# A change to a kernel

A Trainium2 kernel in Tile. Each change is traced through the code before it is run; then its result is given, and at the end why.

## The inputs

From the reference program:

~~~python
D_MODEL = 1024
BATCH = 1
SEQ = 512
DEPTH = 1
DEC_BATCH = 1
DEC_SEQ = 64
PAST_LEN = 512
CHUNK = 64
D_A = D_MODEL
D_B = D_MODEL
CONV_A_WIDTH = 3
CONV_B_WIDTH = 31
D_FF = 2816
D_IN = 3 * D_A + 2 * D_B + 2 * D_MODEL
EPS = 1e-6
kernel_name = "hybrid_streaming_conv_encoder_step"
_drawn_inputs = setup_inputs
def setup_inputs(seed: int = 0) -> dict:
    key = jax.random.key(seed)
    k = jax.random.split(key, 24)
    f32 = jnp.float32
    def nrm(kk, shape, scale):
        return jax.random.normal(kk, shape, f32) * scale
    def gain(kk, shape):
        return 1.0 + 0.02 * jax.random.normal(kk, shape, f32)
    L = DEPTH
    return {
        "x_prompt": nrm(k[0], (BATCH, SEQ, D_MODEL), 1.0),
        "x_sample": nrm(k[1], (DEC_BATCH, DEC_SEQ, D_MODEL), 1.0),
        "cache_conv_a": nrm(k[2], (L, DEC_BATCH, CONV_A_WIDTH - 1, D_A), 1.0),
        "cache_conv_b": nrm(k[3], (L, DEC_BATCH, CONV_B_WIDTH - 1, D_B), 1.0),
        "ffn1_norm": gain(k[4], (L, D_MODEL)),
        "ffn1_w_gate_up": nrm(k[5], (L, D_MODEL, 2 * D_FF), D_MODEL ** -0.5),
        "ffn1_w_down": nrm(k[6], (L, D_FF, D_MODEL), D_FF ** -0.5),
        "mix_norm": gain(k[7], (L, D_MODEL)),
        "w_in": nrm(k[8], (L, D_MODEL, D_IN), D_MODEL ** -0.5),
        "conv_a_w": nrm(k[9], (L, CONV_A_WIDTH, D_A), CONV_A_WIDTH ** -0.5),
        "conv_b_w": nrm(k[10], (L, CONV_B_WIDTH, D_B), CONV_B_WIDTH ** -0.5),
        "conv_b_bias": nrm(k[11], (L, D_B), 0.02),
        "conv_b_ln_g": gain(k[12], (L, D_B)),
        "conv_b_ln_b": nrm(k[13], (L, D_B), 0.02),
        "w_a_out": nrm(k[14], (L, D_A, D_MODEL), D_A ** -0.5),
        "w_b_out": nrm(k[15], (L, D_B, D_MODEL), D_B ** -0.5),
        "w_out": nrm(k[16], (L, D_MODEL, D_MODEL), D_MODEL ** -0.5),
        "ffn2_norm": gain(k[17], (L, D_MODEL)),
        "ffn2_w_gate_up": nrm(k[18], (L, D_MODEL, 2 * D_FF), D_MODEL ** -0.5),
        "ffn2_w_down": nrm(k[19], (L, D_FF, D_MODEL), D_FF ** -0.5),
        "final_norm": gain(k[20], (D_MODEL,)),
    }
def setup_inputs(seed=0):
    import zlib
    import numpy as np
    out = dict(_drawn_inputs(seed))
    spreads = {}
    factors = {'ffn1_norm': 4.79,
     'conv_b_bias': 5.01,
     'conv_b_ln_g': 46.387,
     'conv_b_ln_b': 45.075,
     'ffn2_norm': 8.0,
     'final_norm': 8.704,
     'cache_conv_a': 5.662}
    for name, (base, spread) in spreads.items():
        noise = np.random.default_rng([zlib.crc32(name.encode()), seed]).standard_normal(out[name].shape)
        drawn = base * np.exp(spread * noise) if base else spread * noise
        out[name] = __import__('jax').numpy.asarray(drawn.astype(out[name].dtype))
    for name, factor in factors.items():
        out[name] = (out[name] * factor).astype(out[name].dtype)
    return out
~~~

## The kernel

This version passes the check below.

~~~python
from contextlib import ExitStack, contextmanager
import concourse.bass as bass
import concourse.tile as tile
from concourse import mybir
from concourse._compat import with_exitstack
F32 = mybir.dt.float32
F32R = mybir.dt.float32r
I32 = mybir.dt.int32
AF = mybir.ActivationFunctionType
ALU = mybir.AluOpType
P = 128
D = 1024
KT = D // P
DFF = 2816
FT = DFF // P
SEQ = 512
DSEQ = 64
T = SEQ + DSEQ
H = T // 2
EPS = 1e-6
WA, WB = 3, 31
HA, HB = WA - 1, WB - 1
LA = HA + SEQ + HA + DSEQ
LB = HB + SEQ + HB + DSEQ
R_N1, R_NM, R_N2, R_NF = 0, 1, 2, 3
R_CA = 4
R_CB = R_CA + WA
R_BIAS = R_CB + WB
R_LG, R_LB = R_BIAS + 1, R_BIAS + 2
R_HA = R_LB + 1
R_HB = R_HA + HA
NPAR = R_HB + HB
NHIST = 2 * HB + 2 * HA
GROUPS = (range(0, FT // 2), range(FT // 2, FT))
LATE = range(4, KT)
@with_exitstack
def tile_encoder_step(
    ctx: ExitStack,
    tc: tile.TileContext,
    x, params, ffn1_gu, ffn1_dn, w_in, w_a_out, w_b_out, w_out, ffn2_gu, ffn2_dn,
    y, hist,
):
    nc = tc.nc
    cpool = ctx.enter_context(tc.tile_pool(name="cpool", bufs=1))
    wraw = ctx.enter_context(tc.tile_pool(name="wraw", bufs=3))
    wsp = ctx.enter_context(tc.tile_pool(name="wsp", bufs=3))
    act = ctx.enter_context(tc.tile_pool(name="act", bufs=49))
    tmp = ctx.enter_context(tc.tile_pool(name="tmp", bufs=3))
    rpool = ctx.enter_context(tc.tile_pool(name="rpool", bufs=1))
    mmps = ctx.enter_context(tc.tile_pool(name="mmps", bufs=3, space=bass.MemoryType.PSUM))
    auxps = ctx.enter_context(tc.tile_pool(name="auxps", bufs=2, space=bass.MemoryType.PSUM))
    uid = [0]
    def nm(s):
        uid[0] += 1
        return f"{s}_{uid[0]}"
    def atile(dt=F32, n=T):
        return act.tile([P, LB], dt, tag="act", name=nm("act"))[:, :n]
    def ttile():
        return tmp.tile([P, T], F32, tag="tmp", name=nm("tmp"))
    def psum2():
        return mmps.tile([P, 2, 512], F32, tag="mm", name=nm("mm"))
    def halves(ap):
        return ap.rearrange("p (s n) -> p s n", s=2)
    def half(ap, s):
        return ap[:, s * H : (s + 1) * H]
    @contextmanager
    def background():
        at = tc.cur_priority
        tc.cur_priority = at + 1_000_000
        yield
        tc.cur_priority = at
    ones = cpool.tile([P, P], F32, tag="ones", name="ones")
    nc.gpsimd.memset(ones, 1.0)
    prm = cpool.tile([P, KT, NPAR], F32, tag="prm", name="prm")
    nc.scalar.dma_start(prm, params.rearrange("p (j r) -> p j r", j=KT))
    hst = cpool.tile([P, KT, NHIST], F32, tag="hst", name="hst")
    X = [cpool.tile([P, T], F32, tag=f"x{j}", name=f"x{j}") for j in range(KT)]
    def par(j, r, n=1):
        return prm[:, j, r : r + n]
    class Stream:
        def __init__(self, ahead):
            self.src, self.ready, self.ahead, self.done = [], {}, ahead, 0
        def add(self, w, row0, k, col0, eng="dve", kept=False):
            ap = w[0, row0 : row0 + k * P, col0 : col0 + P].rearrange("(k p) n -> p k n", p=P)
            self.src.append((ap, k, eng, kept))
            return len(self.src) - 1
        def prep(self):
            n = self.done
            self.done += 1
            ap, k, eng, kept = self.src[n]
            raw = wraw.tile([P, KT, P], F32, tag="raw", name=nm("raw"))[:, :k, :]
            nc.sync.dma_start(raw, ap)
            if kept:
                hi, lo = (atile(F32R, k * P).rearrange("p (k n) -> p k n", n=P) for _ in range(2))
            else:
                hi, lo = (
                    wsp.tile([P, KT, P], F32R, tag=t, name=nm(t))[:, :k, :] for t in ("whi", "wlo")
                )
            nc.scalar.copy(hi, raw)
            e = nc.gpsimd if eng == "pool" else nc.vector
            e.tensor_tensor(lo, raw, hi.bitcast(F32), op=ALU.subtract)
            self.ready[n] = (hi, lo)
        def get(self, n):
            while self.done < min(len(self.src), n + 1 + self.ahead):
                self.prep()
            return self.ready.pop(n)
    ws = Stream(2)
    plan = {}
    def plan_tile(name, w, row0, ks, col0, **how):
        plan[name] = []
        for k in ks:
            plan[name].append(ws.add(w, row0, k, col0, **how))
            row0 += k * P
    FIRST = [("f1", "g", 0), ("f1", "u", 0), ("f1", "g", 1)]
    def gu_col(part, i):
        return i * P + (DFF if part == "u" else 0)
    def plan_ffn(f, gu, dn):
        for g, grp in enumerate(GROUPS):
            for i in grp:
                for part in "gu":
                    if (f, part, i) not in plan:
                        plan_tile((f, part, i), gu, 0, (KT,), gu_col(part, i))
            for j in range(KT):
                kept = f == "f2" and g == 1 and j in LATE
                plan_tile(
                    (f, "d", g, j), dn, grp[0] * P, (4, 4, 3) if kept else (6, 5), j * P, kept=kept
                )
    for name in FIRST:
        plan[name] = []
    for c in range(2):
        for name in FIRST:
            plan[name].append(ws.add(ffn1_gu, c * 4 * P, 4, gu_col(*name[1:]), kept=True))
    plan_ffn("f1", ffn1_gu, ffn1_dn)
    for j in range(KT):
        for b in (4, 3):
            plan_tile(("p", b, j), w_in, 0, (KT,), b * D + j * P)
    for j in range(KT):
        for b in (1, 2, 0):
            plan_tile(("p", b, j), w_in, 0, (KT,), b * D + j * P, eng="pool")
    for j in range(KT):
        plan_tile(("p", 5, j), w_in, 0, (KT,), 5 * D + j * P, eng="pool")
        plan_tile(("ya", j), w_a_out, 0, (KT,), j * P, eng="pool")
    for j in range(KT):
        plan_tile(("p", 6, j), w_in, 0, (KT,), 6 * D + j * P, eng="pool")
    for j in range(KT):
        plan_tile(("yb", j), w_b_out, 0, (KT,), j * P)
    for j in range(KT):
        plan_tile(("o", j), w_out, 0, (KT,), j * P)
    plan_ffn("f2", ffn2_gu, ffn2_dn)
    def mm(ps, w, kk, xs, first, last, parts=(0, 1)):
        (whi, wlo), (xh, xl) = w, xs
        for n, (a, b) in enumerate(((whi, xh), (whi, xl), (wlo, xh))):
            for s in parts:
                nc.tensor.matmul(
                    ps[:, s, :H], a[:, kk, :], half(b, s),
                    start=first and n == 0, stop=last and n == 2,
                )
    def chunks(name):
        got = []
        for n in plan[name]:
            w = ws.get(n)
            got += [(w, kk) for kk in range(ws.src[n][1])]
        return got
    early = {}
    def product(name, xs):
        if name in early:
            return early.pop(name)[:, :, :H]
        ps = psum2()
        k = 0
        for n in plan[name]:
            w = ws.get(n)
            for kk in range(ws.src[n][1]):
                mm(ps, w, kk, xs[k], k == 0, k == len(xs) - 1)
                k += 1
        return ps[:, :, :H]
    def split(v):
        hi, lo = atile(F32R), atile(F32R)
        nc.scalar.copy(hi, v)
        nc.vector.tensor_tensor(lo, v, hi.bitcast(F32), op=ALU.subtract)
        return hi, lo
    def split_scaled(v, g):
        hi, lo = atile(F32R), atile(F32R)
        nc.scalar.activation(hi, v, AF.Copy, scale=g)
        nc.vector.scalar_tensor_tensor(lo, v, g, hi.bitcast(F32), op0=ALU.mult, op1=ALU.subtract)
        return hi, lo
    class Sum:
        def __init__(self):
            self.acc = rpool.tile([P, T], F32, tag="acc", name=nm("acc"), bufs=2)
            self.n, self.last = 0, None
        def out(self):
            self.n += 1
            if self.n == 1:
                return self.acc
            self.last = ttile()
            return self.last
        def add(self, e):
            if 1 < self.n < KT:
                e.tensor_tensor(self.acc, self.acc, self.last, op=ALU.add)
        def square(self, v, e=None):
            nc.scalar.activation(self.out(), v, AF.Square)
            self.add(e or nc.gpsimd)
        def total(self, s):
            p = auxps.tile([P, 512], F32, tag="aux", name=nm("aux"))[:, :H]
            nc.tensor.matmul(p, ones, half(self.acc, s), start=True, stop=False)
            nc.tensor.matmul(p, ones, half(self.last, s), start=False, stop=True)
            return p
    def rsqrt(out, a, scr):
        nc.vector.tensor_scalar(
            out.bitcast(I32), a.bitcast(I32), -0.5, 1597463007.0, op0=ALU.mult, op1=ALU.add
        )
        for _ in range(3):
            nc.vector.scalar_tensor_tensor(scr, out, -0.5, out, op0=ALU.mult, op1=ALU.mult)
            nc.vector.tensor_tensor(scr, scr, a, op=ALU.mult)
            nc.vector.scalar_tensor_tensor(out, scr, 1.5, out, op0=ALU.add, op1=ALU.mult)
    def rstd(total, parts=(0, 1)):
        a = rpool.tile([P, T], F32, tag="ra", name=nm("ra"))
        r = rpool.tile([P, T], F32, tag="r", name=nm("r"), bufs=2)
        for s in parts:
            nc.vector.tensor_scalar(
                half(a, s), total.total(s), 1.0 / D, EPS, op0=ALU.mult, op1=ALU.add
            )
        span = slice(parts[0] * H, (parts[-1] + 1) * H)
        rsqrt(r[:, span], a[:, span], ttile()[:, span])
        return r
    ss = Sum()
    xg = []
    for j in range(KT):
        nc.sync.dma_start(X[j], x[j * P : (j + 1) * P, :])
        if j < 2 * len(FIRST):
            ws.prep()
        xg.append(split_scaled(X[j], par(j, R_N1)))
    for j in range(KT):
        ss.square(X[j])
    first = {name: psum2() for name in FIRST}
    firstw = {name: [ws.ready.pop(n) for n in plan[name]] for name in FIRST}
    for k in range(KT):
        for name in FIRST:
            mm(first[name], firstw[name][k // 4], k % 4, xg[k], k == 0, k == KT - 1)
    early.update(first)
    def update(j, ps):
        nc.vector.scalar_tensor_tensor(halves(X[j]), ps, 0.5, halves(X[j]), op0=ALU.mult, op1=ALU.add)
    def ffn(f, xg, sums, finish):
        R = None
        for g, grp in enumerate(GROUPS):
            hs = []
            for i in grp:
                t = ttile()
                ps = product((f, "g", i), xg)
                if R is None:
                    R = rstd(sums)
                nc.vector.tensor_tensor(halves(t), ps, halves(R), op=ALU.mult)
                nc.scalar.activation(t, t, AF.Silu)
                nc.gpsimd.tensor_tensor(t, t, R, op=ALU.mult)
                ps = product((f, "u", i), xg)
                nc.vector.tensor_tensor(halves(t), ps, halves(t), op=ALU.mult)
                hs.append(split(t))
            if g == 0:
                for j in range(KT):
                    update(j, product((f, "d", g, j), hs))
            else:
                finish(hs)
    def finish1(hs):
        for j in range(KT):
            update(j, product(("f1", "d", 1, j), hs))
            nxg.append(split_scaled(X[j], par(j, R_NM)))
            nss.square(X[j])
    nss, nxg = Sum(), []
    ffn("f1", xg, ss, finish1)
    ss, xg = nss, nxg
    def gated(name, xs, t, dst, h):
        ps = product(name, xs)
        for d0, s, n0, n in ((h, 0, 0, H), (h + H, 1, 0, SEQ - H), (2 * h + SEQ, 1, SEQ - H, DSEQ)):
            nc.vector.tensor_tensor(
                dst[:, d0 : d0 + n], ps[:, s, n0 : n0 + n], t[:, s * H + n0 : s * H + n0 + n],
                op=ALU.mult,
            )
    def history(dst, h, j, r_h, col):
        nc.gpsimd.memset(dst[:, :h], 0.0)
        nc.gpsimd.tensor_copy(dst[:, h + SEQ : 2 * h + SEQ], par(j, r_h, h))
    def keep_history(src, h, length, j, col):
        nc.gpsimd.tensor_copy(hst[:, j, col : col + h], src[:, SEQ : SEQ + h])
        nc.gpsimd.tensor_copy(hst[:, j, col + h : col + 2 * h], src[:, length - h : length])
    lnsum = Sum()
    R = None
    C = []
    for j in range(KT):
        t = ttile()
        ps = product(("p", 4, j), xg)
        if R is None:
            R = rstd(ss)
        nc.vector.tensor_tensor(halves(t), ps, halves(R), op=ALU.mult)
        nc.scalar.activation(t, t, AF.Sigmoid)
        nc.gpsimd.tensor_tensor(t, t, R, op=ALU.mult)
        G = atile(F32, LB)
        history(G, HB, j, R_HB, 0)
        gated(("p", 3, j), xg, t, G, HB)
        keep_history(G, HB, LB, j, 0)
        with background():
            N = LB - HB
            w = atile(F32, N)
            nc.vector.tensor_scalar(
                w, G[:, 0:N], par(j, R_CB), par(j, R_BIAS), op0=ALU.mult, op1=ALU.add
            )
            for k in range(1, WB - 1):
                nc.vector.scalar_tensor_tensor(
                    w, G[:, k : k + N], par(j, R_CB + k), w, op0=ALU.mult, op1=ALU.add
                )
            k = WB - 1
            c = atile()
            for o, i, n in ((0, 0, SEQ), (SEQ, HB + SEQ, DSEQ)):
                nc.vector.scalar_tensor_tensor(
                    c[:, o : o + n], G[:, i + k : i + k + n], par(j, R_CB + k), w[:, i : i + n],
                    op0=ALU.mult, op1=ALU.add,
                )
            nc.gpsimd.tensor_copy(lnsum.out(), c)
            lnsum.add(nc.gpsimd)
        C.append(c)
    AB = []
    for j in range(KT):
        t = ttile()
        ps = product(("p", 1, j), xg)
        nc.vector.tensor_tensor(halves(t), ps, halves(R), op=ALU.mult)
        nc.gpsimd.tensor_tensor(t, t, R, op=ALU.mult)
        G = atile(F32, LA)
        history(G, HA, j, R_HA, 2 * HB)
        gated(("p", 2, j), xg, t, G, HA)
        keep_history(G, HA, LA, j, 2 * HB)
        N = LA - HA
        w = atile(F32, N)
        nc.scalar.activation(w, G[:, 0:N], AF.Copy, scale=par(j, R_CA))
        for k in range(1, WA):
            nc.vector.scalar_tensor_tensor(
                w, G[:, k : k + N], par(j, R_CA + k), w, op0=ALU.mult, op1=ALU.add
            )
        a = ttile()
        for o, i, n in ((0, 0, SEQ), (SEQ, HA + SEQ, DSEQ)):
            nc.gpsimd.tensor_tensor(a[:, o : o + n], w[:, i : i + n], R[:, o : o + n], op=ALU.mult)
        ps = product(("p", 0, j), xg)
        nc.vector.tensor_tensor(halves(a), ps, halves(a), op=ALU.mult)
        AB.append(split(a))
    nc.scalar.dma_start(hist.rearrange("(j p) n -> p j n", p=P), hst)
    M = []
    for j in range(KT):
        t = ttile()
        ps = product(("p", 5, j), xg)
        nc.vector.tensor_tensor(halves(t), ps, halves(R), op=ALU.mult)
        nc.scalar.activation(t, t, AF.Sigmoid)
        ps = product(("ya", j), AB)
        m = atile()
        nc.vector.tensor_tensor(halves(m), ps, halves(t), op=ALU.mult)
        M.append(m)
    SGB = []
    for j in range(KT):
        sg = atile()
        ps = product(("p", 6, j), xg)
        nc.vector.tensor_tensor(halves(sg), ps, halves(R), op=ALU.mult)
        nc.scalar.activation(sg, sg, AF.Sigmoid)
        SGB.append(sg)
    mu = rpool.tile([P, T], F32, tag="ra", name="mu")
    for s in range(2):
        nc.scalar.mul(half(mu, s), lnsum.total(s), 1.0 / D)
    var = Sum()
    for j in range(KT):
        nc.vector.tensor_tensor(C[j], C[j], mu, op=ALU.subtract)
        var.square(C[j], nc.vector if j % 2 else nc.gpsimd)
    RL = rstd(var)
    BA = []
    for j in range(KT):
        nc.vector.tensor_tensor(C[j], C[j], RL, op=ALU.mult)
        t = ttile()
        nc.scalar.activation(t, C[j], AF.Sigmoid, scale=par(j, R_LG), bias=par(j, R_LB))
        nc.vector.tensor_scalar(C[j], C[j], par(j, R_LG), par(j, R_LB), op0=ALU.mult, op1=ALU.add)
        nc.vector.tensor_tensor(t, t, C[j], op=ALU.mult)
        BA.append(split(t))
    MS = []
    for j in range(KT):
        ps = product(("yb", j), BA)
        nc.vector.tensor_tensor(halves(SGB[j]), ps, halves(SGB[j]), op=ALU.mult)
        nc.vector.tensor_tensor(M[j], M[j], SGB[j], op=ALU.add)
        MS.append(split(M[j]))
    ss = Sum()
    xg = []
    for j in range(KT):
        ps = product(("o", j), MS)
        nc.vector.tensor_tensor(halves(X[j]), ps, halves(X[j]), op=ALU.add)
        xg.append(split_scaled(X[j], par(j, R_N2)))
        ss.square(X[j])
    def finish2(hs):
        fsum = Sum()
        for j in range(LATE[0]):
            update(j, product(("f2", "d", 1, j), hs))
            fsum.square(X[j])
        late = {}
        ydst = y.rearrange("(q a p) t -> q p a t", a=2, p=P)
        for s in range(2):
            fsum.n = LATE[0]
            for j in LATE:
                if s == 0:
                    late[j] = chunks(("f2", "d", 1, j))
                ps = psum2()
                for k, (w, kk) in enumerate(late[j]):
                    mm(ps, w, kk, hs[k], k == 0, k == len(hs) - 1, parts=(s,))
                xj = half(X[j], s)
                nc.vector.scalar_tensor_tensor(xj, ps[:, s, :H], 0.5, xj, op0=ALU.mult, op1=ALU.add)
                sq = half(fsum.out(), s)
                nc.scalar.activation(sq, xj, AF.Square)
                if j < KT - 1:
                    nc.gpsimd.tensor_tensor(half(fsum.acc, s), half(fsum.acc, s), sq, op=ALU.add)
            ys = []
            for q in range(KT // 2):
                yt = atile()
                for a in range(2):
                    nc.scalar.activation(
                        half(yt, a), half(X[2 * q + a], s), AF.Copy, scale=par(2 * q + a, R_NF)
                    )
                ys.append(yt)
            RF = half(rstd(fsum, (s,)), s)
            for q, yt in enumerate(ys):
                e = nc.gpsimd if q == 1 else nc.vector
                for a in range(2):
                    e.tensor_tensor(half(yt, a), half(yt, a), RF, op=ALU.mult)
                d = nc.scalar if q % 2 else nc.sync
                d.dma_start(ydst[q, :, :, s * H : (s + 1) * H], halves(yt))
    ffn("f2", xg, ss, finish2)
_WEIGHTS = [
    'ffn1_w_gate_up', 'ffn1_w_down', 'w_in', 'w_a_out', 'w_b_out', 'w_out', 'ffn2_w_gate_up',
    'ffn2_w_down',
]
def kernel(**inputs):
    import numpy as _np
    import concourse.bacc as _bacc
    import concourse.tile as _tile
    from concourse import mybir as _mybir
    from concourse.bass_utils import run_bass_kernel_spmd as _run
    def rows(name):
        return _np.asarray(inputs[name]).reshape(-1, D)
    x = _np.ascontiguousarray(_np.concatenate([rows('x_prompt'), rows('x_sample')]).T)
    params = _np.concatenate([rows(n) for n in (
        'ffn1_norm', 'mix_norm', 'ffn2_norm', 'final_norm', 'conv_a_w', 'conv_b_w', 'conv_b_bias',
        'conv_b_ln_g', 'conv_b_ln_b', 'cache_conv_a', 'cache_conv_b')])
    params = _np.ascontiguousarray(
        params.reshape(NPAR, KT, P).transpose(2, 1, 0)).reshape(P, KT * NPAR)
    nc = _bacc.Bacc("TRN2", target_bir_lowering=False, num_devices=1)
    arrays, args = {}, []
    given = {'x': x, 'params': params}
    given.update((n, _np.ascontiguousarray(inputs[n])) for n in _WEIGHTS)
    for name, a in given.items():
        arrays[f"in_{name}_dram"] = a
        args.append(nc.dram_tensor(f"in_{name}_dram", a.shape, _mybir.dt.from_np(a.dtype), kind="ExternalInput").ap())
    for name, shape in (("y", (D, T)), ("hist", (D, NHIST))):
        args.append(nc.dram_tensor(f"out_{name}_dram", shape, F32, kind="ExternalOutput").ap())
    with _tile.TileContext(nc) as tc:
        tile_encoder_step(tc, *args)
    r = _run(nc, [arrays], core_ids=[0]).results[0]
    y = _np.ascontiguousarray(r["out_y_dram"].T)
    hist = _np.ascontiguousarray(r["out_hist_dram"].T)[None, None]
    b, a = 2 * HB, 2 * HB + HA
    return (
        y[None, :SEQ], y[None, SEQ:],
        hist[:, :, b:a], hist[:, :, :HB], hist[:, :, a:], hist[:, :, HB:b],
    )
~~~

## The check

Each version is built for the chip and then run in the instruction-level simulator with its race detector on. The run must end, and the outputs must be finite and agree with the reference within bounds. A version can fail by a data race, a semaphore race, a deadlock, NaN or inf, wrong values, a read of memory that it has not written, or a refusal by the build. The simulator fills memory that was never written with NaN and refuses most reads of bytes that still belong to an earlier tile. Tile gives a tile its slot at its first write; tiles of one tag take their slots in the order in which the code first writes them, while other ready work may be reordered; a deadlock over slots is found when the kernel is built.

## Change 1, to the kernel above

~~~diff
--- before.py
+++ after.py
@@ -44,7 +44,8 @@
     cpool = ctx.enter_context(tc.tile_pool(name="cpool", bufs=1))
     wraw = ctx.enter_context(tc.tile_pool(name="wraw", bufs=3))
     wsp = ctx.enter_context(tc.tile_pool(name="wsp", bufs=3))
-    act = ctx.enter_context(tc.tile_pool(name="act", bufs=49))
+    act = ctx.enter_context(tc.tile_pool(name="act", bufs=38))
+    conv = ctx.enter_context(tc.tile_pool(name="conv", bufs=KT))
     tmp = ctx.enter_context(tc.tile_pool(name="tmp", bufs=3))
     rpool = ctx.enter_context(tc.tile_pool(name="rpool", bufs=1))
     mmps = ctx.enter_context(tc.tile_pool(name="mmps", bufs=3, space=bass.MemoryType.PSUM))
@@ -55,6 +56,8 @@
         return f"{s}_{uid[0]}"
     def atile(dt=F32, n=T):
         return act.tile([P, LB], dt, tag="act", name=nm("act"))[:, :n]
+    def ctile():
+        return conv.tile([P, T], F32, tag="c", name=nm("c"))
     def ttile():
         return tmp.tile([P, T], F32, tag="tmp", name=nm("tmp"))
     def psum2():
@@ -199,6 +202,14 @@
         def square(self, v, e=None):
             nc.scalar.activation(self.out(), v, AF.Square)
             self.add(e or nc.gpsimd)
+        def plain(self, v):
+            self.n += 1
+            if self.n == 1:
+                nc.gpsimd.tensor_copy(self.acc, v)
+            elif self.n < KT:
+                nc.gpsimd.tensor_tensor(self.acc, self.acc, v, op=ALU.add)
+            else:
+                self.last = v
         def total(self, s):
             p = auxps.tile([P, 512], F32, tag="aux", name=nm("aux"))[:, :H]
             nc.tensor.matmul(p, ones, half(self.acc, s), start=True, stop=False)
@@ -297,7 +308,7 @@
         keep_history(G, HB, LB, j, 0)
         with background():
             N = LB - HB
-            w = atile(F32, N)
+            w = conv.tile([P, LB], F32, tag="w", name=nm("w"), bufs=2)[:, :N]
             nc.vector.tensor_scalar(
                 w, G[:, 0:N], par(j, R_CB), par(j, R_BIAS), op0=ALU.mult, op1=ALU.add
             )
@@ -306,14 +317,13 @@
                     w, G[:, k : k + N], par(j, R_CB + k), w, op0=ALU.mult, op1=ALU.add
                 )
             k = WB - 1
-            c = atile()
+            c = ctile()
             for o, i, n in ((0, 0, SEQ), (SEQ, HB + SEQ, DSEQ)):
                 nc.vector.scalar_tensor_tensor(
                     c[:, o : o + n], G[:, i + k : i + k + n], par(j, R_CB + k), w[:, i : i + n],
                     op0=ALU.mult, op1=ALU.add,
                 )
-            nc.gpsimd.tensor_copy(lnsum.out(), c)
-            lnsum.add(nc.gpsimd)
+            lnsum.plain(c)
         C.append(c)
     AB = []
     for j in range(KT):
~~~

### Trace

1. Hunks in order.
   - Pool `act` drops from `bufs=49` to `bufs=38`, and a new pool `conv` has `bufs=KT` = 8.
   - `ctile()` gives a [P, 576] F32 tile, tag `c`, in `conv`.
   - `Sum.plain` copies into or adds to `acc`, or keeps the eighth value as `last`.
   - The convolution's `w` moves to `conv`, tag `w`, `bufs=2`, width 636.
   - `c` moves from `act` to tag `c`.
   - `lnsum.plain(c)` replaces the copy into `lnsum.out()` and the `lnsum.add`.

2. Space. LB = 30+512+30+64 = 636, so an `act` tile is 2544 bytes and its slot, padded to a multiple of 32, is 2560. Before: 49 × 2560 = 125440. After: 38 × 2560 = 97280, plus 8 × 2304 = 18432 for `c`, plus 2 × 2560 = 5120 for `w`, giving 120832. The total shrinks by 4608 bytes, and the three other SBUF pools with `rpool` are untouched, so room is not lost.

3. Does `plain` lose or misplace an addend? At j=0, `self.n` becomes 1 and `tensor_copy(self.acc, v)` writes all 576 columns. At j=3, n=4 takes the add. At j=7, n=8 is not below KT, so `self.last = v`. `total(s)` then multiplies `ones` with `acc` and with `last`. That gives seven terms plus one, the same sum as before.

4. Is `c` safe as `last`? Its two spans, 0..511 and 512..575, are written before `plain` reads it. It is F32 in SBUF, legal for GpSimd and as a moving operand. The first overwrite is `nc.vector.tensor_tensor(C[j], C[j], mu, op=ALU.subtract)`. It needs `mu`, which is made from both totals, so the reads of `C[7]` precede it. Tile also orders tracked write-after-read pairs.

5. Can tags `c` or `w` run short? Tag `c` has 8 slots for 8 tiles, all live until the layer norm is done. Tag `w` has two slots, each released after the two closing `scalar_tensor_tensor` calls of its j; the third `w` waits only for the first j's arithmetic. No cycle is formed there.

6. Now the 38 `act` slots, phase by phase. At the start, six kept entries give 12 tiles and `xg` gives 8 × 2 = 16, so 28. In `ffn("f1")`, group 0 has 11 indices, so `hs` is 22 tiles; with `xg` that is 38, after the first 12 are freed by the early products. Group 1's first split waits for the down products of group 0, which depend on nothing in group 1. In `finish1`, 22 of `hs` plus 16 of `nxg` is again 38, the old `xg` being dead. These just fit.

7. Convolutions. `xg` holds 16 and up to 8 `G` tiles may linger behind the background work. A later tile can then wait for a `G`, but the release needs only vector work on `w` and `c`, whose slots are separate. That work is ready and can be reordered ahead, so a wait here is not a cycle.

8. Products with `AB`. `xg` 16 + `AB` 16 + `M` 8 = 40, two over. Does `M[6]` block for ever? It evacuates the PSUM of `("ya", 6)`, so one of three `mm` slots is held. `("p", 5, 7)` and `("ya", 7)` can take the other two, and `t` has three slots. The last `("ya", 7)` matmul releases `AB` without needing `M[6]`. The printed lines leave a way through, provided other ready work is placed while `M[6]` waits.

9. Later middle phases. `M` 8, `SGB` 8 and `BA` 16 make 32 once `xg` is dead, and `MS` adds 16. `SGB[j]` and `M[j]` free a slot or two per j, while `MS` takes two per j, so the count stays at 32. The output projection then holds `MS` 16 plus new `xg` 16 = 32. These fit.

10. `ffn("f2")`, group 1. `hs` is again 11 × 2 = 22. Which down weights use `act`? `kept = f == "f2" and g == 1 and j in LATE` covers j = 4..7, with pieces `(4, 4, 3)`. Each piece takes `atile(F32R, k * P)` twice. So each j takes 6 tiles, and four j take 24.

11. How long do those live? With `s == 0`, `late[j] = chunks(("f2", "d", 1, j))` collects them; the same `late[j]` is read again at `s == 1`. Every `hs[k]` is also read for both halves and every j in LATE. So before any matmul of `s == 1`, 22 + 24 = 46 tiles must be live together. The old 49 covered 46, leaving three for `ys`; the fourth could wait for `late[4]` at `s == 1`.

12. With 38 slots, 22 of `hs` leave 16 for kept weights. j=4 takes 6, j=5 takes 6, and j=6 takes 4, its first two pieces. The third piece of j=6 needs a 39th slot. Could anything be freed? `xg` is already dead and counted out. `hs` is freed only after `s == 1`, j=7. The tiles of `late[4]` are freed only after `s == 1`, j=4.

13. Could the scheduler run `s == 1`, j=4 early to free its six? Its `ps = psum2()` is tag `mm`, whose tiles are first written in code order: s=0 j=6, s=0 j=7, then s=1 j=4. The first write for s=0 j=7 needs the weights of j=7, and these come behind the third piece of j=6 in tag `act`. So s=1 j=4 cannot start, and the missing slot can never be released. The cycle is closed: the kept piece waits for `late[4]` or `hs`, and both wait for work behind the kept piece.

14. Weighing. The new sum and `conv` buffers hold. The `M[6]` wait in step 8 is only a possible stall, while the slot cycle of steps 10 to 13 is independent of schedule: 46 tiles live at once against 38. The forecast is a deadlock over the slots of tag `act`, found while the kernel is built, before any value is computed.

Verdict before the run: it deadlocks (chance of passing: 3 in 100).

### Result

The version deadlocked.

~~~text
DeadlockException: Deadlock detected!
Tile act_1290_13172 (needed by I-13174, InstTensorCopy from kernel.py::102) is waiting for a slot of tag 'act' of pool 'act' (bufs=38); all of that tag's slots are held by act_1123_11533, act_1124_11534, act_1134_11652, act_1135_11653, act_1145_11771, act_1146_11772, act_1156_11890, act_1157_11891, act_1167_12009, act_1168_12010, act_1178_12128, act_1179_12129, act_1189_12247, act_1190_12248, act_1200_12366, act_1201_12367, act_1211_12485, act_1212_12486, act_1222_12604, act_1223_12605, act_1233_12723, act_1234_12724, act_1261_12978, act_1262_12979, act_1264_13020, act_1265_13021, act_1268_130 [cut]
Tile raw_1300_13226 (needed by I-13227, InstDMACopy from kernel.py::95) is waiting for a slot of tag 'raw' of pool 'wraw' (bufs=3); all of that tag's slots are held by raw_1289_13170, raw_1292_13176, raw_1295_13182.
If the tiles on a line above must be live at the same time, raise bufs= for their tag or give some of them another tag.
  line 462, in kernel: with _tile.TileContext(nc) as tc:
~~~

## Trying a fix

Step 12 found it: `act_1290_13172`, written by a `TensorCopy` at line 102, finds all 38 `act` slots held (list cut), likely 22 of `hs` and 16 kept weights. The repair must house 8 of 24 weights elsewhere; tag `c`, dead after the layer norm, has 8 slots.

~~~diff
--- before.py
+++ after.py
@@ -57,6 +57,6 @@
     def atile(dt=F32, n=T):
         return act.tile([P, LB], dt, tag="act", name=nm("act"))[:, :n]
-    def ctile():
-        return conv.tile([P, T], F32, tag="c", name=nm("c"))
+    def ctile(dt=F32, n=T):
+        return conv.tile([P, T], dt, tag="c", name=nm("c"))[:, :n]
     def ttile():
         return tmp.tile([P, T], F32, tag="tmp", name=nm("tmp"))
@@ -95,5 +95,6 @@
             nc.sync.dma_start(raw, ap)
             if kept:
-                hi, lo = (atile(F32R, k * P).rearrange("p (k n) -> p k n", n=P) for _ in range(2))
+                take = ctile if k == 3 else atile
+                hi, lo = (take(F32R, k * P).rearrange("p (k n) -> p k n", n=P) for _ in range(2))
             else:
                 hi, lo = (
~~~

The four kept pieces with `k == 3` take exactly 8 slots of tag `c`, each 1536 of 2304 bytes, leaving 22 + 16 = 38 in `act`. Space is unchanged. The risk is `ys`: its first tiles now wait for `late[4]` at `s == 1`. Those matmuls need no `ys`, so ready work should release four slots. The earlier 40-tile phase was already placed. Chance of passing: 88 in 100.

The patched version passed the check.

The pass confirms that the `k == 3` pieces fit tag `c` and that `ys` can wait; it was not run on a chip. The patch cures the fault. "The repair must house 8 of 24 weights elsewhere" is too strict. Eight is the number that lets all 24 be live at once while `act` stays at 38, but the order of first writes alone asks for less (see the hindsight), and the 4608 bytes saved would pay for a 39th slot. No smaller repair was run. Given up are the three slots that 49 left for `ys`; all four tiles of `s == 0` now wait for `late[4]`.

## Why change 1 failed

The deciding rule is in the message and in the check's slot rule: a tile waits until a slot of its tag is released, and tiles of one tag are first written in code order. Before the change, 49 `act` slots held the 46 tiles that both halves of `finish2` read, so every kept weight could be placed before `s == 1` had to release anything.

On a chip. The build stops while the instructions are being ordered, so no program exists and nothing reaches a chip.

The trace in hindsight. Steps 10, 12 and 13 decided it. Steps 11 and 14 overstate in saying that all 46 tiles must be live before any matmul of `s == 1`. The `mm` tile of `s == 0`, j=7 gets its slot at its first matmul, which reads only the first piece of j=7. So the order of first writes forces the 22 of `hs`, 18 tiles for j=4 to 6 and 1 for j=7 (the `hi` of its first piece), which is 41, before `s == 1`, j=4 can start. That is still more than 38, so the deadlock follows all the same.

Step 2 miscounts in "the three other SBUF pools with `rpool`": there are four besides `rpool`, namely `cpool`, `wraw`, `wsp` and `tmp`; all are untouched, so its conclusion stands. Step 7 is too narrow in "only vector work": the GpSimd copies of `keep_history` also read `G`, but they need no `act` slot, so no cycle follows. Step 8's possible stall at `M[6]` is not where the build stopped, and the patched version, still with 38 slots, was built and passed.

To carry over. When a change lowers `bufs` of a shared tag, add up the tiles that must be live together in every later phase, here weights kept for a second half plus `hs`, before trusting that a moved buffer paid for the cut.
